# A change to a kernel

A Trainium2 kernel in raw Bass. Each change is traced through the code before it is run; then its result is given, and at the end why.

## The inputs

From the reference program:

~~~python
D_MODEL = 1024
BATCH = 1
SEQ = 256
DEPTH = 2
N_META = 16
Q_BLOCK = 128
GROUP_HEAD_DIM = 64
D_MIX = D_MODEL
ATTN_HEADS = 8
ATTN_HEAD_DIM = 64
D_ATTN = ATTN_HEADS * ATTN_HEAD_DIM
D_CONV = D_MIX // 4
D_SC = D_MIX - D_ATTN - D_CONV
CONV_KERNEL = 31
SC_KERNEL = 3
D_FF = 2816
FFN_KERNEL = 3
RMS_EPS = 1e-6
LN_EPS = 1e-5
IN_SPLITS = (D_ATTN, D_ATTN, D_ATTN, ATTN_HEADS,
             D_CONV, D_CONV,
             D_SC, D_SC, D_SC)
D_IN = sum(IN_SPLITS)
NEG_INF = -1e30
DEPTH_2 = 1
GRID_W = 64
CTX_LEN = 256
M_HEADS = 8
M_QK_DIM = 64
M_V_DIM = 128
M_QK = M_HEADS * M_QK_DIM
M_V = M_HEADS * M_V_DIM
M_CHUNK = 64
H_HEADS = 8
H_K_DIM = 128
H_V_DIM = 128
H_K = H_HEADS * H_K_DIM
H_V = H_HEADS * H_V_DIM
H_CHUNK = 16
FFN_HIDDEN = 2816
N_MOD = 9
EPS = 1e-6
PROJ_SIZES = (M_QK, M_QK, M_V, M_V, 2 * M_HEADS, 2 * M_HEADS,
              H_K, 2 * H_K, H_V, H_V, D_MODEL, D_MODEL)
_drawn_inputs = setup_inputs
def setup_inputs(seed=0):
    out = dict(first_inputs(seed))
    for name, value in second_inputs(seed + 1).items():
        if name != "x":
            out[name + "_2"] = value
    return out
def setup_inputs(seed=0):
    import zlib
    import numpy as np
    out = dict(_drawn_inputs(seed))
    spreads = {}
    factors = {'a_ln_b': 4.203,
     'ada_b_2': 4.217,
     'ffn1_norm_2': 5.877,
     'mix_norm_2': 4.338,
     'mlstm_norm_2': 61.347,
     'hgrn_lb_logits_2': 8.0,
     'hgrn_norm_2': 8.0,
     'ffn2_norm_2': 5.898}
    for name, (base, spread) in spreads.items():
        noise = np.random.default_rng([zlib.crc32(name.encode()), seed]).standard_normal(out[name].shape)
        drawn = base * np.exp(spread * noise) if base else spread * noise
        out[name] = jnp.asarray(drawn.astype(out[name].dtype))
    for name, factor in factors.items():
        out[name] = (out[name] * factor).astype(out[name].dtype)
    return out
~~~

## The kernel

This version passes the check below. Parts that the changes do not touch are left out, as marked.

~~~python
import itertools
from contextlib import ExitStack
import numpy as np
import concourse.bass as bass
from concourse import mybir
F32 = mybir.dt.float32
U8 = mybir.dt.uint8
ALU = mybir.AluOpType
ACT = mybir.ActivationFunctionType
AX_X = mybir.AxisListType.X
P = 128
D = 1024
KD = D // P
META = 16
SEQ = 256
T1 = META + SEQ
LAYERS = 2
# ... lines 18 to 21 left out
FF = 2816
KF = FF // P
SLOTS = 4
SK = KF // 2
# ... lines 26 to 32 left out
C_PRE, C_POST, C_HEAD, C_FPRE, C_FPOST, C_DWB, C_LNG, C_LNB, C_DW = 0, 8, 16, 24, 32, 40, 42, 44, 46
# ... lines 34 to 37 left out
NPAR = C_BF + 1
# ... lines 39 to 49 left out
        self.eng, self.places = eng, places
        self.count = {}
    def now(self, sem):
        return self.count.get(sem.name, 0)
    def skip(self, sem, n=1):
        self.count[sem.name] = self.count.get(sem.name, 0) + n
    def next(self, sem, n=1):
        self.skip(sem, n)
        return self.now(sem)
    def inc(self, sem, n=1):
        self.skip(sem, n)
        return n
# ... lines 62 to 66 left out
class Semaphores:
    def __init__(self, new):
        self.order_act = new("order_act")
        self.order_dve = new("order_dve")
        self.order_pool = new("order_pool")
# ... lines 72 to 116 left out
        self.ysq = new("ysq")
        self.h_new = new("h_new")
        self.tsum = new("tsum")
        self.wsum = new("wsum")
        self.prod = new("prod")
        self.snap = new("snap")
        self.cg_in = new("cg_in")
        self.cg_act = new("cg_act")
        self.first_sums = new("first_sums")
# ... lines 126 to 131 stand in the diff
        self.sg = new("sg")
        self.hid = new("hid")
# ... lines 134 to 136 left out
        self.sqc = new("sqc")
        self.cstat = new("cstat")
# ... lines 139 to 145 left out
        self.x2_ready = new("x2_ready")
# ... lines 147 to 186 left out
        self.at = new("at")
# ... lines 188 to 199 left out
        self.land = [new(f"land{r}") for r in range(SLOTS)]
        self.half = [new(f"half{r}") for r in range(SLOTS)]
        self.done = [new(f"done{r}") for r in range(SLOTS)]
        self.free = [new(f"free{b}") for b in range(8)]
def first_and_second_block(nc, a, out):
    places = {}
    ctx = ExitStack()
    with ctx:
        def sb(name, shape, dt=F32):
            return ctx.enter_context(nc.sbuf_tensor(name, shape, dt))
        S = Semaphores(lambda name: ctx.enter_context(nc.semaphore(name)))
        bank = [ctx.enter_context(nc.psum_tensor(f"bank{b}", [P, 512], F32)) for b in range(8)]
        W = [sb(f"W{r}", [P, SK, SW]) for r in range(SLOTS)]
# ... lines 213 to 223 left out
        H2 = sb("H2", [P, KD, 2 * SEQ])
        U = sb("U", [P, KD, 2 * SEQ])
        SQ = sb("SQ", [P, KD, 2 * SEQ])
        RS = sb("RS", [P, 2 * SEQ])
        LNT = sb("LNT", [P, 2 * SEQ])
        PLs = [sb(f"PL{l}", [P, NPAR]) for l in range(LAYERS)]
# ... lines 230 to 234 left out
        GATE = sb("GATE", [P, 3, KD, 2])
# ... lines 236 to 239 left out
        tri = sb("tri", [P, 2, P])
# ... lines 241 to 247 stand in the diff
                self.at = 0
            def __call__(self, *shape):
                n = int(np.prod(shape))
# ... lines 251 to 258 left out
        cut = Cut()
        XT = cut(5, D)
        CR = cut(P)
        cut = Cut()
        HID = cut(KF, T1)
        UU = HID[:, KF - KD:KF, :]
        Y = cut(KD, T1)
        Z = cut(2, 4, T1)
        CZ = cut(4, T1)
# ... lines 268 to 273 stand in the diff
        QA = cut(HEADS, T1)
# ... lines 275 to 290 left out
        cut.at = 0
        SP = [cut(384) for _ in range(3)]
# ... lines 293 to 296 left out
        cut.at = 0
# ... lines 298 to 300 left out
        cut = Cut()
        HID2 = cut(KF, 2 * SEQ)
# ... lines 303 to 308 stand in the diff
        HG = cut(HEADS, SEQ)
        MRG = cut(HEADS, SEQ)
        cut.at -= HEADS * SEQ
# ... lines 312 to 330 left out
        cut.at = HEADS * SEQ
# ... lines 332 to 352 left out
        cut.at = ARENA_WORDS - 4 * SW
# ... lines 354 to 356 left out
        SN = H1[:, :, :].rearrange("p a b -> p (a b)")[:, 0:8 * SEQ].rearrange("p (b i n) -> p b i n", b=2, i=4)
        WS = [SQ[:, 4 * b:4 * b + 4, :].rearrange("p i (k m) -> p i k m", k=4) for b in range(2)]
        CHAIN = ((0, 1, 7), (2, 3, 4))
        def token_halves(v):
            return v.rearrange("p k (c n j) -> p k n c j", c=2, n=2)
        def all_tokens(h, c):
            return token_halves(U[:, 4 * h:4 * h + 4, :])[:, :, c]
        def layer_tokens(h, c):
# ... lines 365 to 370 stand in the diff
        HHT = SQ[:, 4:8, :].rearrange("p a b -> p (a b)").rearrange("p (a b) -> p a b", a=KD)
# ... lines 372 to 392 left out
        def _(eng):
# ... lines 394 to 499 left out
            for g in range(2):
# ... lines 501 to 506 stand in the diff
            for i in range(PAIRS):
# ... lines 508 to 535 left out
        def _(eng):
# ... lines 537 to 543 left out
            mm = eng.matmul
            def take(b):
                eng.wait_ge(S.free[b], p.next(S.free[b]))
            eng.wait_ge(S.x_in, p.next(S.x_in, 128))
            widths = (P, P, META, P, P)
            for n, (t, half) in enumerate((t, half) for t in range(5) for half in range(2)):
                b, w = 4 + n % 4, widths[t]
                take(b)
                for k in range(4):
                    kk = 4 * half + k
# ... lines 554 to 565 left out
            def slot_fm(r, rhs, n, k=KD, tiles=2, m=P, wait_u=False, ready=S.u):
                eng.wait_ge(S.land[r], p.next(S.land[r], 16))
                for t in range(tiles):
                    b = 2 * (r % 2) + t
                    take(b)
                    for kk in range(k):
                        if wait_u and t == 0:
                            eng.wait_ge(ready, p.now(ready) - (KD - 1 - kk))
                        last = mm(bank[b][0:m, 0:n], W[r][:, kk, t * P:t * P + m], rhs(kk), start=kk == 0, stop=kk == k - 1)
                    sem = S.done[r] if t == tiles - 1 else S.half[r]
# ... lines 576 to 607 stand in the diff
# ... lines 608 to 614 left out
            def ada_columns(o, q):
                eng.wait_ge(S.ada_rows, p.next(S.ada_rows))
                for n in range(4):
                    last = mm(o[:, 2 * n:2 * n + 2], AR[:, q % 2, n * P:(n + 1) * P], SEL[:, :], start=True, stop=True,
                              skip_group_check=True)
                return last
            def mean_square(n, b=4, ready=S.sqa, full=S.stat, src=None):
                take(b)
                eng.wait_ge(ready, p.next(ready))
                mm(bank[b][:, 0:n], mean_d[:, :], SQ[:, 0, 0:n] if src is None else src, start=True, stop=True).then_inc(full, p.inc(full))
# ... lines 625 to 666 left out
            for l in range(LAYERS):
# ... lines 668 to 817 left out
                slot_fm(0, u1, T1, wait_u=True, ready=S.us)
# ... lines 819 to 848 stand in the diff
                return U[:, kk, :]
            def square_sum(n):
                stat(SQ, n, True, 1, ready=S.x2_ready)
# ... lines 852 to 878 left out
            def ffn(rhs, n, slot, extra=None):
                if not extra:
                    p.skip(S.u, KD)
                for g in range(11):
# ... lines 883 to 885 left out
                    elif g:
                        if g == 1:
# ... lines 888 to 896 stand in the diff
                    if extra:
# ... lines 898 to 919 stand in the diff
# ... lines 920 to 963 left out
            def align():
                eng.wait_ge(S.gf, p.next(S.gf))
                take(6)
                for d in range(2):
                    r = slice(64 + 32 * d, 64 + 32 * d + HEADS)
                    last = mm(bank[6][32 * d:32 * d + HEADS, :], ident[r, r], GF[r, :], start=True, stop=True,
                              skip_group_check=True)
# ... lines 971 to 1011 left out
                def sums(h):
                    eng.wait_ge(S.e_ready, p.next(S.e_ready))
                    if h == 0:
                        eng.wait_ge(S.c0, p.next(S.c0))
                    take(6)
                    take(7)
                    r0 = DH * h
                    for d in range(2):
                        for t in range(2):
                            blocks = [(0, 0), (2, 1)][t:t + 1]
                            if (d, t) == (0, 1):
                                blocks = [(1, 0)] + blocks
                            if (d, t) == (1, 0):
                                blocks = [(1, 1)] + blocks
                            last = group(bank[6 + d][:, t * VW:(t + 1) * VW],
                                         [(QW[r0:r0 + DH, d, t * P:(t + 1) * P], C0[r0:r0 + DH, d, :])] +
                                         [(EE[:, h, 3 * d + b, :], MV[:, s, h, :]) for b, s in blocks])
                    last.then_inc(S.num_full, p.inc(S.num_full))
# ... lines 1030 to 1122 left out
            def context(par):
                eng.wait_ge(S.qr, p.next(S.qr))
                eng.wait_ge(S.kc, p.next(S.kc, 2))
                for h in range(2):
                    take(6 + h)
                    for s_ in range(2):
                        last = group(bank[6 + h][:, s_ * SEQ:(s_ + 1) * SEQ],
                                     [(KK[par][:, 1, d, h, s_ * P:(s_ + 1) * P], QF[:, 1 - d, h, :]) for d in range(2)])
                last.then_inc(S.ct_full, p.inc(S.ct_full))
# ... lines 1132 to 1185 left out
        def _(eng):
            p = Count(eng, places)
            def fill(v, x):
                eng.memset(v, x).then_inc(S.order_pool, p.inc(S.order_pool))
                eng.wait_ge(S.order_pool, p.now(S.order_pool))
# ... lines 1191 to 1241 left out
            for l in range(LAYERS):
# ... lines 1243 to 1275 left out
                for n in range(18):
                    r = (2 + n) % 4
# ... lines 1278 to 1289 stand in the diff
                for n, src in enumerate((NGM[r, :], G4[r, 2, :])):
# ... lines 1291 to 1302 left out
        def _(eng):
# ... lines 1304 to 1335 left out
            def prepare(c):
                for k in range(KD):
                    if c != C_PRE or l:
# ... lines 1339 to 1355 stand in the diff
                r = (r + 1) % 4
                eng.wait_ge(S.done[r], p.next(S.done[r]))
                act(AR[:, q % 2, :], bank[b][:, :], ACT.Copy).then_inc(S.ada_rows, p.inc(S.ada_rows))
# ... lines 1359 to 1363 left out
            for l in range(LAYERS):
# ... lines 1365 to 1414 left out
                def mixed(pair):
                    eng.wait_ge(S.yt_full, p.next(S.yt_full))
                    act(YC[:, pair, :], bank[7][:, 0:T1], ACT.Copy).then_inc(S.order_act, p.inc(S.order_act))
                    eng.wait_ge(S.order_act, p.now(S.order_act))
                    eng.sem_inc(S.free[7], 1)
# ... lines 1420 to 1491 left out
                def up(g, r, first=False):
                    if first:
                        p.skip(S.z_used)
                    else:
                        eng.wait_ge(S.z_used, p.next(S.z_used))
                        for s in range(2):
                            for t in range(2):
                                tile(r + s, t, lambda b: act(Z[:, g, 2 * s + t, :], b[:, 0:T1], ACT.Copy), sem=S.z)
                    eng.wait_ge(S.cg, p.next(S.cg))
# ... lines 1501 to 1507 stand in the diff
                        for t in range(2):
                            c = C_FC + 2 * 2 * KF + s * KF + 2 * g + t
                            eng.wait_ge(S.zt, p.next(S.zt))
                            act(CZ[:, 2 * s + t, :], Z[:, g % 2, 2 * s + t, :], ACT.Copy, scale=PLs[l][:, c:c + 1]).then_inc(S.tap, p.inc(S.tap))
# ... lines 1512 to 1516 left out
                tables(LOG_EXP)
# ... lines 1518 to 1538 stand in the diff
                rstd(4, T1, RS[:, 0:T1], S.rs)
            for k in range(KD):
                eng.wait_ge(S.h_new, p.next(S.h_new))
                act(SQ[:, k, 0:SEQ], H2[:, k, 0:SEQ], ACT.Square).then_inc(S.sq, p.inc(S.sq))
# ... lines 1543 to 1567 left out
            def ffn(n, slot, i_norm, shift, extra=None):
# ... lines 1569 to 1577 left out
                tables(SILU)
# ... lines 1579 to 1585 stand in the diff
                        group(g, slot(g))
                    if extra:
# ... lines 1588 to 1597 stand in the diff
                eng.wait_ge(S.ada_full, p.next(S.ada_full))
# ... lines 1599 to 1771 left out
        def _(eng):
# ... lines 1773 to 1811 left out
            def add_up(m, ready, n=T1):
                eng.wait_ge(ready, p.next(ready))
                if m:
                    if m > 1:
                        eng.wait_ge(S.sqs, p.now(S.sqs))
                    sem = S.sqa if m == KD - 1 else S.sqs
                    tt(SQ[:, 0, 0:n], SQ[:, 0, 0:n], SQ[:, m, 0:n], ALU.add).then_inc(sem, p.inc(sem))
            def residual(last=False):
                n = SEQ if last else T1
                eng.wait_ge(S.rs, p.next(S.rs))
                for k in range(KD + 3):
# ... lines 1823 to 1826 left out
                    if 0 < k <= KD:
                        dst = H2[:, k - 1, 0:SEQ] if last else H1[:, k - 1, :]
# ... lines 1829 to 1860 left out
            def copy_parameters2(b):
# ... lines 1862 to 1876 left out
                tt(lv[:, 2], L[:, :, 0, :], lv[:, 0], ALU.subtract).then_inc(S.order_dve, p.inc(S.order_dve))
                eng.wait_ge(S.order_dve, p.now(S.order_dve))
                tt(lv[:, 3], L[:, :, 1, :], lv[:, 0], ALU.subtract).then_inc(S.order_dve, p.inc(S.order_dve))
                eng.wait_ge(S.order_dve, p.now(S.order_dve))
                ts(NB[:, :], P2[:, B_HF:B_HF + 16], -1.0, None, ALU.mult).then_inc(S.order_dve, p.inc(S.order_dve))
# ... lines 1882 to 1896 stand in the diff
                eng.reciprocal(LBC[:, 1, :], LBC[:, 1, :]).then_inc(S.order_dve, p.inc(S.order_dve))
                eng.wait_ge(S.order_dve, p.now(S.order_dve))
                tt(LBC[:, 0, :], LBC[:, 2, :], LBC[:, 1, :], ALU.mult).then_inc(S.order_dve, p.inc(S.order_dve))
                eng.wait_ge(S.order_dve, p.now(S.order_dve))
                ts(LBC[:, 1, :], LBC[:, 0, :], -1.0, 1.0, ALU.mult, ALU.add).then_inc(S.order_dve, p.inc(S.order_dve))
                eng.wait_ge(S.order_dve, p.now(S.order_dve))
                modulation(4, 0, 16, norm_at=(0,))
            def context_norm():
                eng.wait_ge(S.rsx, p.next(S.rsx))
                for k in range(KD):
                    stt(U[:, k, SEQ:2 * SEQ], H2[:, k, SEQ:2 * SEQ], GS[:, 0, k, 1:2], RSX, ALU.mult, ALU.mult).then_inc(S.un, p.inc(S.un))
# ... lines 1908 to 1914 left out
            def strip_half(r, t, h):
                return W[r][:, 4 * h:4 * h + 4, t * P:(t + 1) * P]
            def weight_sums(r, n):
# ... lines 1918 to 1924 left out
                tt(o[:, 3], strip_half(r, 0, 1), o[:, 1], ALU.subtract).then_inc(S.wsum, p.inc(S.wsum))
            def last_sums(r, n):
                o = WS[n % 2]
                eng.wait_ge(S.first_sums, p.next(S.first_sums))
# ... lines 1929 to 1945 stand in the diff
                if each:
                    each(0)
                eng.wait_ge(S.prod, p.next(S.prod))
                tt(dst(1).rearrange("p (a b) -> p a b", a=2), sn[:, 2:4, :],
                   bank[x][:, 0:w].unsqueeze(1).to_broadcast([P, 2, w]), ALU.add).then_inc(sem[1], p.inc(sem[1]))
                eng.wait_ge(sem[1], p.now(sem[1]))
                eng.sem_inc(S.free[x], 1)
                if each:
                    each(1)
            for l in range(LAYERS):
# ... lines 1956 to 2047 left out
                def up(g, n):
                    for i in range(4):
# ... lines 2050 to 2060 left out
                        stt(CZ[:, i, 2:], Z[:, g, i, 0:T1 - 2], w(0), CZ[:, i, 2:], ALU.mult, ALU.add).then_inc(sem, p.inc(sem))
                        eng.wait_ge(sem, p.now(sem))
                    eng.wait_ge(S.sg, p.next(S.sg))
                    tt(HID[:, bass.ds(n * 2, 2), :], SG[:, :, :], CZ[:, 2:4, :], ALU.mult).then_inc(S.hid, p.inc(S.hid))
                    eng.wait_ge(S.hid, p.now(S.hid))
# ... lines 2066 to 2072 stand in the diff
                                return par(C_FC + tap * 2 * KF + s * KF + 2 * g + t)
                            eng.wait_ge(S.tap, p.next(S.tap))
                            stt(CZ[:, i, 1:], Z[:, g % 2, i, 0:T1 - 1], w(1), CZ[:, i, 1:], ALU.mult, ALU.add).then_inc(S.order_dve, p.inc(S.order_dve))
                            eng.wait_ge(S.order_dve, p.now(S.order_dve))
                            sem = S.cg if i == 1 else S.order_dve
                            stt(CZ[:, i, 2:], Z[:, g % 2, i, 0:T1 - 2], w(0), CZ[:, i, 2:], ALU.mult, ALU.add).then_inc(sem, p.inc(sem))
# ... lines 2079 to 2087 left out
                token_sums(layer_tokens, [TBL[:, i] for i in range(4)])
                last_sums(2, 0)
                up(1, 1)
# ... lines 2091 to 2102 stand in the diff
                eng.wait_ge(S.free[b], p.now(S.free[b]))
# ... lines 2104 to 2126 left out
            def ffn(n, slot, i_norm, extra=None):
# ... lines 2128 to 2132 left out
                def group(g, r, m):
# ... lines 2134 to 2138 left out
                    for t in range(2):
# ... lines 2140 to 2142 left out
                        tt(HID2[:, m + t, 0:n], SG2[:, g % 2, t, 0:n], bank[b][:, 0:n], ALU.mult).then_inc(S.free[b], p.inc(S.free[b]))
                        eng.wait_ge(S.free[b], p.now(S.free[b]))
                    eng.sem_inc(S.hid, p.inc(S.hid))
                    eng.sem_inc(S.sg2, p.inc(S.sg2))
                def strassen_group(g):
# ... lines 2148 to 2154 stand in the diff
                        if t == 0:
                            eng.wait_ge(S.cg_act, p.next(S.cg_act))
                        sem = S.hid if t else S.order_dve
                        x, y, o = SG2[:, g % 2, t, 0:n], CU[:, t, 0:n], HID2[:, 2 * g + t, 0:n]
                        if extra:
                            x, y = (v.rearrange("p (n c j) -> p n c j", n=2, c=2) for v in (x, y))
# ... lines 2161 to 2167 stand in the diff
                    token_sums(all_tokens, [TB[:, i].rearrange("p k (c j) -> p k c j", c=2) for i in range(4)])
                else:
                    token_sums(latent_tokens, [TBF[:, i] for i in range(4)])
                for g in range(11):
# ... lines 2172 to 2178 left out
                    if extra:
                        p.skip(S.done[3])
                        p.skip(S.done[0])
# ... lines 2182 to 2201 stand in the diff
            norm(2 * SEQ, 1)
# ... lines 2203 to 2522 left out
~~~

## The check

Each version is built for the chip and then run in the instruction-level simulator with its race detector on. The run must end, and the outputs must be finite and agree with the reference within bounds. A version can fail by a data race, a semaphore race, a deadlock, NaN or inf, wrong values, a read of memory that it has not written, or a refusal by the build. The simulator fills memory that was never written with NaN and refuses most reads of bytes that still belong to an earlier tile.

## Change 1, to the kernel above

~~~diff
--- before.py
+++ after.py
@@ -126,6 +126,7 @@
         self.zt = new("zt")
         self.tap = new("tap")
         self.ws_free = new("ws_free")
+        self.part = new("part")
         self.z = new("z")
         self.z_used = new("z_used")
         self.cg = new("cg")
@@ -241,7 +242,7 @@
         lmask = sb("lmask", [P, 7, P], U8)
         HIB = sb("HIB", [P, D])
         SQC, SQX, RSX = HIB[:, 0:SEQ], HIB[:, SEQ:2 * SEQ], HIB[:, 2 * SEQ:3 * SEQ]
-        ARENA_WORDS = 20400
+        ARENA_WORDS = 20736
         arena = sb("arena", [P, ARENA_WORDS])
         class Cut:
             def __init__(self):
@@ -268,6 +269,10 @@
         SG = cut(2, T1)
         TMP = cut(T1)
         TBL = cut(4, 4, T1 // 2)
+        cut.at = KF * T1 + KD * T1
+        TDL = cut(3, SK, T1 // 2)
+        WDL = cut(4, SK, P)
+        CDL = cut(2, T1)
         SNL = cut(8, T1 // 2).rearrange("p (b i) n -> p b i n", b=2)
         cut.at = KF * T1 + KD * T1
         cut.at = KF * T1
@@ -303,6 +308,8 @@
         SG2 = cut(2, 2, 2 * SEQ)
         TB = cut(4, 4, SEQ)
         CU = cut(2, 2 * SEQ)
+        cut.at = KF * 2 * SEQ
+        TD = cut(3, SK, SEQ)
         BIASES = cut.at = ARENA_WORDS - 4 * SW - 2 * D - 512
         VB, OB, KB = cut(D), cut(D), cut(512)
         cut = Cut()
@@ -365,6 +372,17 @@
             return U[:, 4 * h:4 * h + 4, c * (T1 // 2):(c + 1) * (T1 // 2)]
         def latent_tokens(h, c):
             return U[:, 4 * h:4 * h + 4, c * P:(c + 1) * P]
+        def both_sequences(h, c):
+            return HID2[:, SK * h:SK * (h + 1), :].rearrange("p k (c n j) -> p k n c j", c=2, n=2)[:, :, c]
+        def latent_hidden(h, c):
+            return HID2[:, SK * h:SK * (h + 1), c * P:(c + 1) * P]
+        def layer_hidden(h, c):
+            return HID[:, SK * h:SK * (h + 1), c * (T1 // 2):(c + 1) * (T1 // 2)]
+        u_flat = U[:, :, :].rearrange("p a b -> p (a b)")
+        q_flat = SQ[:, 2:KD, :].rearrange("p a b -> p (a b)")
+        WD = [v[:, i * SK * P:(i + 1) * SK * P].rearrange("p (k m) -> p k m", k=SK) for v in (u_flat, q_flat) for i in range(2)]
+        CD = u_flat[:, 2 * SK * P:2 * SK * P + 4 * SEQ].rearrange("p (a b) -> p a b", a=2)
+        TDF = TD.rearrange("p i k n -> p (i k n)")[:, 0:3 * SK * P].rearrange("p (i k n) -> p i k n", i=3, k=SK)
         TBF = TB.rearrange("p i k n -> p (i k n)")[:, 0:16 * P].rearrange("p (i k n) -> p i k n", i=4, k=4)
         SNF = SN.rearrange("p b i n -> p (b i n)")[:, 0:8 * P].rearrange("p (b i n) -> p b i n", b=2, i=4)
         HMT = SQ[:, 0:4, :].rearrange("p a b -> p (a b)").rearrange("p (a b) -> p a b", a=KD)
@@ -501,6 +519,7 @@
                 for d in range(2):
                     eng.dma_start(W[3][:, 0:KD, 64 * g + 32 * d:64 * g + 32 * d + 8],
                                   strip(w_mix, M_IF + 16 * g + 8 * d, n=8)).then_inc(S.land[3], p.inc(S.land[3], 16))
+            eng.wait_ge(S.x2_ready, p.next(S.x2_ready))
             for dst, c, n in ((KB, M_K, 512), (VB, M_V, D), (OB, M_O, D)):
                 eng.dma_start(dst, a["mix_b_in_2"][0, c:c + n].partition_broadcast(P)).then_inc(S.mb, p.inc(S.mb, 16))
             eng.dma_start(HIB[:, :], a["mix_b_in_2"][0, R_I:R_I + D].partition_broadcast(P)).then_inc(S.hib, p.inc(S.hib, 16))
@@ -576,32 +595,58 @@
                     last.then_inc(sem, p.inc(sem))
             def u1(kk):
                 return U[:, kk, 0:T1]
-            def seven_products(r, n, w, tokens, sums):
-                x, y, z = CHAIN[r % 2]
-                raw = lambda t, h: lambda k: W[r][:, 4 * h + k, t * P:(t + 1) * P]
-                summed = lambda i: lambda k: WS[n % 2][:, i, k, :]
-                mixed = lambda i: lambda k: sums[:, i, k, :]
-                token = lambda h, c: lambda k: tokens(h, c)[:, k]
-                def product(o, left, right, fresh=True):
-                    for k in range(4):
-                        last = mm(o, left(k), right(k), start=fresh and k == 0, stop=k == 3, skip_group_check=True)
+            def seven_products(chain, kt, w, slots, left, right, sums, ready=(1, 0, 0), fresh_tokens=False, hidden=False):
+                x, y, z = CHAIN[chain]
+                def product(o, a, b, adds=False, release=()):
+                    for k in range(kt):
+                        last = mm(o, a(k), b[:, k], start=not adds and k == 0, stop=k == kt - 1, skip_group_check=True)
+                        if k < len(release):
+                            last.then_inc(S.done[release[k]], p.inc(S.done[release[k]]))
                     return last
-                eng.wait_ge(S.land[r], p.next(S.land[r], 16))
+                def summed_tokens():
+                    if fresh_tokens:
+                        eng.wait_ge(S.tsum, p.next(S.tsum))
+                def strip_half(t, h):
+                    if len(slots) == 2:
+                        return lambda k: W[slots[h]][:, k, t * P:(t + 1) * P]
+                    return lambda k: W[slots[0]][:, kt * h + k, t * P:(t + 1) * P]
+                def sums_of(i):
+                    return lambda k: left(i)[:, k]
+                eng.wait_ge(S.land[slots[0]], p.next(S.land[slots[0]], 16))
+                if hidden:
+                    eng.wait_ge(S.hid, p.now(S.hid) - 5)
                 take(x)
-                product(bank[x][:, 0:w], raw(0, 0), token(0, 0)).then_inc(S.prod, p.inc(S.prod))
+                product(bank[x][:, 0:w], strip_half(0, 0), right(0, 0)).then_inc(S.prod, p.inc(S.prod))
+                if len(slots) == 2:
+                    eng.wait_ge(S.land[slots[1]], p.next(S.land[slots[1]], 16))
+                if hidden:
+                    eng.wait_ge(S.hid, p.now(S.hid))
                 take(y)
-                product(bank[y][:, 0:w], raw(0, 1), token(1, 0))
+                product(bank[y][:, 0:w], strip_half(0, 1), right(1, 0))
                 take(z)
-                eng.wait_ge(S.wsum, p.next(S.wsum))
-                product(bank[z][:, 0:w], summed(0), mixed(0)).then_inc(S.prod, p.inc(S.prod))
+                eng.wait_ge(S.wsum, p.next(S.wsum, ready[0]))
+                summed_tokens()
+                product(bank[z][:, 0:w], sums_of(0), sums(0)).then_inc(S.prod, p.inc(S.prod))
+                if ready[1]:
+                    eng.wait_ge(S.wsum, p.next(S.wsum, ready[1]))
+                summed_tokens()
                 eng.wait_ge(S.snap, p.next(S.snap))
-                product(bank[x][:, 0:w], summed(1), mixed(1), False).then_inc(S.prod, p.inc(S.prod))
-                product(bank[y][:, w:2 * w], raw(1, 1), mixed(3)).then_inc(S.done[r], p.inc(S.done[r]))
+                product(bank[x][:, 0:w], sums_of(1), sums(1), True).then_inc(S.prod, p.inc(S.prod))
+                summed_tokens()
+                product(bank[y][:, w:2 * w], strip_half(1, 1), sums(3)).then_inc(S.prod, p.inc(S.prod))
+                if ready[2]:
+                    eng.wait_ge(S.wsum, p.next(S.wsum, ready[2]))
                 eng.wait_ge(S.snap, p.next(S.snap))
-                product(bank[z][:, 0:w], summed(3), token(1, 1), False).then_inc(S.prod, p.inc(S.prod))
+                product(bank[z][:, 0:w], sums_of(3), right(1, 1), True, slots).then_inc(S.prod, p.inc(S.prod))
+                summed_tokens()
                 eng.wait_ge(S.snap, p.next(S.snap))
-                product(bank[x][:, 0:w], summed(2), mixed(2), False).then_inc(S.prod, p.inc(S.prod))
+                product(bank[x][:, 0:w], sums_of(2), sums(2), True).then_inc(S.prod, p.inc(S.prod))
                 p.skip(S.snap)
+            def strip_products(r, n, w, tokens, sums):
+                seven_products(r % 2, 4, w, (r,), lambda i: WS[n % 2][:, i], tokens, lambda i: sums[:, i])
+            def down_products(n, w, slots, left, hidden, sums):
+                seven_products(n % 2, SK, w, slots, left, hidden,
+                               lambda i: hidden(0, 1) if i == 2 else sums[:, min(i, 2)], (1, 1, 2), n == 0, True)
             def ada_products(b, r):
                 take(b)
                 for half in range(2):
@@ -819,30 +864,13 @@
                 slot_fm(1, u1, T1)
                 eng.wait_ge(S.tsum, p.next(S.tsum))
                 for n in range(18):
-                    seven_products((2 + n) % 4, n, T1 // 2, layer_tokens, TBL)
+                    strip_products((2 + n) % 4, n, T1 // 2, layer_tokens, TBL)
                 p.skip(S.hid, 11)
-                def down(j, n):
-                    for half in range(2):
-                        r = 2 * j + half
-                        eng.wait_ge(S.land[r], p.next(S.land[r], 16))
-                        eng.wait_ge(S.hid, p.now(S.hid) - (1 - half))
-                        for t in range(2):
-                            b = 2 * j + t
-                            if half == 0:
-                                take(b)
-                            for kk in range(SK):
-                                last = mm(bank[b][:, 0:n], W[r][:, kk, t * P:(t + 1) * P], HID[:, half * SK + kk, 0:n],
-                                          start=half == 0 and kk == 0, stop=half == 1 and kk == SK - 1,
-                                          skip_group_check=True)
-                            if half == 1 and t == 0:
-                                last.then_inc(S.half[r], p.inc(S.half[r]))
-                        last.then_inc(S.done[r], p.inc(S.done[r]))
-                down(0, T1)
-                down(1, T1)
-                if l:
-                    mean_square(SEQ, 5, S.sqc, S.cstat, SQC)
-                down(0, T1)
-                down(1, T1)
+                for n in range(4):
+                    j = 2 * (n % 2)
+                    down_products(n, T1 // 2, (j, j + 1), lambda i: WDL[:, i], layer_hidden, TDL)
+                    if l and n == 1:
+                        mean_square(SEQ, 5, S.sqc, S.cstat, SQC)
                 mean_square(T1)
             p.leave("modulated")
             def u2(kk):
@@ -888,9 +916,9 @@
                             eng.wait_ge(S.tsum, p.next(S.tsum))
                         for i in range(2):
                             if extra:
-                                seven_products(r + i, 2 * g + i, SEQ, all_tokens, TB)
+                                strip_products(r + i, 2 * g + i, SEQ, all_tokens, TB)
                             else:
-                                seven_products(r + i, 2 * g + i, P, latent_tokens, TBF)
+                                strip_products(r + i, 2 * g + i, P, latent_tokens, TBF)
                     else:
                         slot_fm(r, rhs, n, wait_u=g == 0)
                         slot_fm((r + 1) % 4, rhs, n)
@@ -898,22 +926,11 @@
                         extra(g)
                 p.skip(S.hid, 11)
                 for u in range(4):
-                    for half in range(2):
-                        r = (slot(11 + u) + half) % 4
-                        eng.wait_ge(S.land[r], p.next(S.land[r], 16))
-                        eng.wait_ge(S.hid, p.now(S.hid) - (1 - half))
-                        for t in range(2):
-                            b = 2 * (u % 2) + t
-                            if half == 0:
-                                take(b)
-                            for kk in range(SK):
-                                last = mm(bank[b][:, 0:n], W[r][:, kk, t * P:(t + 1) * P],
-                                          HID2[:, half * SK + kk, 0:n],
-                                          start=half == 0 and kk == 0, stop=half == 1 and kk == SK - 1,
-                                          skip_group_check=True)
-                            if half == 1 and t == 0:
-                                last.then_inc(S.half[r], p.inc(S.half[r]))
-                        last.then_inc(S.done[r], p.inc(S.done[r]))
+                    r = slot(11 + u)
+                    if extra:
+                        down_products(u, SEQ, (r, (r + 1) % 4), lambda i: WD[i], both_sequences, TD)
+                    else:
+                        down_products(u, P, (r, (r + 1) % 4), lambda i: WD[i], latent_hidden, TDF)
                     if extra and u < 3:
                         extra(11 + u)
             def ada_turn(q):
@@ -1278,12 +1295,21 @@
                     part = lambda t, h: W[r][:, 4 * h:4 * h + 4, t * P:(t + 1) * P]
                     eng.wait_ge(S.land[r], p.next(S.land[r], 16))
                     if n > 1:
-                        eng.wait_ge(S.prod, p.next(S.prod, 5))
+                        eng.wait_ge(S.prod, p.next(S.prod, 6))
                     eng.tensor_tensor(WS[n % 2][:, 0], part(1, 0), part(1, 1), ALU.add).then_inc(S.order_pool, p.inc(S.order_pool))
                     eng.wait_ge(S.order_pool, p.now(S.order_pool))
                     eng.tensor_tensor(WS[n % 2][:, 2], part(0, 0), part(1, 0), ALU.subtract).then_inc(S.first_sums, p.inc(S.first_sums))
                     eng.wait_ge(S.first_sums, p.now(S.first_sums))
-                p.skip(S.prod, 10)
+                p.skip(S.prod, 12 + 24)
+                if l:
+                    fill(SQC, 0.0)
+                    for k in range(KD):
+                        x = H2[:, k, SEQ:2 * SEQ]
+                        eng.tensor_tensor(SQX, x, x, ALU.mult).then_inc(S.order_pool, p.inc(S.order_pool))
+                        eng.wait_ge(S.order_pool, p.now(S.order_pool))
+                        sem = S.sqc if k == KD - 1 else S.order_pool
+                        eng.tensor_tensor(SQC, SQC, SQX, ALU.add).then_inc(sem, p.inc(sem))
+                        eng.wait_ge(sem, p.now(sem))
             eng.wait_ge(S.gate_exp, p.next(S.gate_exp))
             for d in range(2):
                 r = slice(32 * d, 32 * d + HEADS)
@@ -1339,17 +1365,13 @@
                         eng.wait_ge(S.h_new, p.next(S.h_new))
                     act(UU[:, k, :], H1[:, k, :], ACT.Copy, scale=PLs[l][:, c + k:c + k + 1]).then_inc(S.u, p.inc(S.u))
                     act(SQ[:, k, 0:T1], H1[:, k, :], ACT.Square).then_inc(S.sq, p.inc(S.sq))
-            def snapshots(r, n, w, kept):
-                x, y, z = CHAIN[r % 2]
-                sn = kept[:, n % 2]
-                eng.wait_ge(S.prod, p.next(S.prod))
-                act(sn[:, 0, :], bank[x][:, 0:w], ACT.Copy).then_inc(S.snap, p.inc(S.snap))
-                eng.wait_ge(S.prod, p.next(S.prod))
-                act(sn[:, 3, :], bank[z][:, 0:w], ACT.Copy).then_inc(S.snap, p.inc(S.snap))
-                eng.wait_ge(S.prod, p.next(S.prod))
-                act(sn[:, 1, :], bank[x][:, 0:w], ACT.Copy).then_inc(S.snap, p.inc(S.snap))
-                eng.wait_ge(S.done[r], p.next(S.done[r]))
-                act(sn[:, 2, :], bank[y][:, w:2 * w], ACT.Copy).then_inc(S.snap, p.inc(S.snap))
+            def snapshots(chain, w, sn, slots):
+                x, y, z = CHAIN[chain]
+                for r in slots:
+                    p.skip(S.done[r])
+                for i, b, c in ((0, x, 0), (3, z, 0), (1, x, 0), (2, y, w)):
+                    eng.wait_ge(S.prod, p.next(S.prod))
+                    act(sn[:, i, :], bank[b][:, c:c + w], ACT.Copy).then_inc(S.snap, p.inc(S.snap))
                 p.skip(S.prod, 2)
             def ada_rows(b, r, q):
                 p.skip(S.done[r % 4])
@@ -1501,7 +1523,7 @@
                     act(SG[:, :, :], CZ[:, 0:2, :], ACT.Silu).then_inc(S.sg, p.inc(S.sg))
                 def up_products(g):
                     for s in range(2):
-                        snapshots((2 * g + 2) % 4 + s, 2 * (g - 2) + s, T1 // 2, SNL)
+                        snapshots(s, T1 // 2, SNL[:, s], ((2 * g + 2) % 4 + s,))
                         if s:
                             eng.wait_ge(S.cg, p.next(S.cg))
                             act(SG[:, :, :], CZ[:, 0:2, :], ACT.Silu).then_inc(S.sg, p.inc(S.sg))
@@ -1518,21 +1540,18 @@
                 if l:
                     eng.wait_ge(S.par2_ready, p.next(S.par2_ready))
                     act(LBC[:, 2:4, :], LBC[:, 2:4, :], ACT.Exp).then_inc(S.sig, p.inc(S.sig))
-                for i in range(2):
-                    for j in range(2):
-                        p.skip(S.done[2 * j])
-                        r = 2 * j + 1
-                        for t in range(2):
-                            sem = S.done[r] if t else S.half[r]
-                            eng.wait_ge(sem, p.next(sem))
-                            b = 2 * j + t
-                            m = i * 4 + 2 * j + t
-                            act(SQ[:, m, 0:T1], bank[b][:, 0:T1], ACT.Square).then_inc(S.ysq, p.inc(S.ysq))
-                            act(Y[:, m, :], bank[b][:, 0:T1], ACT.Copy, scale=PLs[l][:, C_FPOST + m:C_FPOST + m + 1]).then_inc(S.order_act, p.inc(S.order_act))
-                            eng.wait_ge(S.order_act, p.now(S.order_act))
-                            eng.sem_inc(S.free[b], 1)
-                    if l and i == 0:
+                for n in range(4):
+                    j = 2 * (n % 2)
+                    snapshots(n % 2, T1 // 2, SNL[:, n % 2], (j, j + 1))
+                    for t in range(2):
+                        m = 2 * n + t
+                        eng.wait_ge(S.part, p.next(S.part))
+                        act(SQ[:, m, 0:T1], CDL[:, t, :], ACT.Square).then_inc(S.ysq, p.inc(S.ysq))
+                        act(Y[:, m, :], CDL[:, t, :], ACT.Copy, scale=PLs[l][:, C_FPOST + m:C_FPOST + m + 1]).then_inc(S.order_act, p.inc(S.order_act))
+                        eng.wait_ge(S.order_act, p.now(S.order_act))
+                    if l and n == 1:
                         rstd(5, SEQ, RSX, S.rsx, full=S.cstat)
+                    if l and n == 2:
                         for k in range(KD):
                             eng.wait_ge(S.un, p.next(S.un))
                             act(U[:, k, SEQ:2 * SEQ], U[:, k, SEQ:2 * SEQ], ACT.Identity, bias=MOD[:, 0, k, 1:2]).then_inc(S.uc, p.inc(S.uc))
@@ -1579,7 +1598,7 @@
                 for g in range(11):
                     if g:
                         for i in range(2):
-                            snapshots(slot(g) + i, 2 * g + i, n // 2, SN if extra else SNF)
+                            snapshots((slot(g) + i) % 2, n // 2, (SN if extra else SNF)[:, i], (slot(g) + i,))
                         eng.wait_ge(S.cg_in, p.next(S.cg_in))
                         act(SG2[:, g % 2, :, 0:n], SG2[:, g % 2, :, 0:n], ACT.Silu).then_inc(S.cg_act, p.inc(S.cg_act))
                     else:
@@ -1588,10 +1607,7 @@
                         extra(g)
                 for u in range(4):
                     r = slot(11 + u)
-                    p.skip(S.done[r])
-                    r = (r + 1) % 4
-                    p.skip(S.half[r])
-                    p.skip(S.done[r])
+                    snapshots(u % 2, n // 2, (SN if extra else SNF)[:, u % 2], (r, (r + 1) % 4))
                     if extra and u < 3:
                         extra(11 + u)
             def ada_turn(q):
@@ -1882,15 +1898,6 @@
                 eng.wait_ge(S.order_dve, p.now(S.order_dve))
                 ts(MQB[:, :], P2[:, B_MQ:B_MQ + 4], DH ** -0.5, None, ALU.mult).then_inc(S.par2_ready, p.inc(S.par2_ready))
             def context():
-                eng.memset(SQC, 0.0).then_inc(S.order_dve, p.inc(S.order_dve))
-                eng.wait_ge(S.order_dve, p.now(S.order_dve))
-                for k in range(KD):
-                    x = H2[:, k, SEQ:2 * SEQ]
-                    tt(SQX, x, x, ALU.mult).then_inc(S.order_dve, p.inc(S.order_dve))
-                    eng.wait_ge(S.order_dve, p.now(S.order_dve))
-                    sem = S.sqc if k == KD - 1 else S.order_dve
-                    tt(SQC, SQC, SQX, ALU.add).then_inc(sem, p.inc(sem))
-                    eng.wait_ge(sem, p.now(sem))
                 eng.wait_ge(S.sig, p.next(S.sig))
                 tt(LBC[:, 1, :], LBC[:, 2, :], LBC[:, 3, :], ALU.add).then_inc(S.order_dve, p.inc(S.order_dve))
                 eng.wait_ge(S.order_dve, p.now(S.order_dve))
@@ -1929,17 +1936,41 @@
                 tt(o[:, 1], o[:, 0], strip_half(r, 0, 0), ALU.subtract).then_inc(S.order_dve, p.inc(S.order_dve))
                 eng.wait_ge(S.order_dve, p.now(S.order_dve))
                 tt(o[:, 3], strip_half(r, 0, 1), o[:, 1], ALU.subtract).then_inc(S.wsum, p.inc(S.wsum))
-            def assemble(r, n, w, kept, dst, sem, each=None):
-                x, y, z = CHAIN[r % 2]
-                sn = kept[:, n % 2]
-                p.skip(S.done[r])
+            def down_token_sums(hidden, o, i):
+                if i == 0:
+                    ins = tt(o[:, 0], hidden(0, 1), hidden(0, 0), ALU.subtract)
+                elif i == 1:
+                    ins = tt(o[:, 1], hidden(1, 1), o[:, 0], ALU.subtract)
+                elif i == 2:
+                    ins = tt(o[:, 2], hidden(1, 0), o[:, 1], ALU.subtract)
+                else:
+                    ins = tt(hidden(0, 1), hidden(1, 1), hidden(0, 1), ALU.subtract)
+                ins.then_inc(S.tsum, p.inc(S.tsum))
+                eng.wait_ge(S.tsum, p.now(S.tsum))
+            def down_sums(n, slots, o, hidden=None, sums=None):
+                a = lambda t, h: W[slots[h]][:, :, t * P:(t + 1) * P]
+                steps = ((0, a(1, 0), a(1, 1), ALU.add), (1, o(0), a(0, 0), ALU.subtract),
+                         (3, a(0, 1), o(1), ALU.subtract), (2, a(0, 0), a(1, 0), ALU.subtract))
+                for r in slots:
+                    eng.wait_ge(S.land[r], p.next(S.land[r], 16))
+                for i, (to, x, y, op) in enumerate(steps):
+                    if n == 0 and i < 3:
+                        down_token_sums(hidden, sums, i)
+                    tt(o(to), x, y, op).then_inc(S.wsum, p.inc(S.wsum))
+                    eng.wait_ge(S.wsum, p.now(S.wsum))
+                if n == 0:
+                    down_token_sums(hidden, sums, 3)
+            def assemble(chain, w, sn, dst, sem, slots, each=None):
+                x, y, z = CHAIN[chain]
+                for r in slots:
+                    p.skip(S.done[r])
                 for b in (x, y, z):
                     p.skip(S.free[b])
                 eng.wait_ge(S.snap, p.next(S.snap, 4))
                 tt(dst(0)[:, 0:w], sn[:, 0, :], bank[y][:, 0:w], ALU.add).then_inc(S.order_dve, p.inc(S.order_dve))
                 eng.wait_ge(S.order_dve, p.now(S.order_dve))
                 eng.sem_inc(S.free[y], 1)
-                eng.wait_ge(S.prod, p.next(S.prod, 4))
+                eng.wait_ge(S.prod, p.next(S.prod, 5))
                 tt(dst(0)[:, w:2 * w], sn[:, 1, :], bank[z][:, 0:w], ALU.add).then_inc(sem[0], p.inc(sem[0]))
                 eng.wait_ge(sem[0], p.now(sem[0]))
                 eng.sem_inc(S.free[z], 1)
@@ -2066,7 +2097,7 @@
                 def up_products(g):
                     for s in range(2):
                         n = 2 * (g - 2) + s
-                        assemble((2 + n) % 4, n, T1 // 2, SNL, lambda t: Z[:, g % 2, 2 * s + t, :], (S.zt, S.zt))
+                        assemble(s, T1 // 2, SNL[:, s], lambda t: Z[:, g % 2, 2 * s + t, :], (S.zt, S.zt), ((2 + n) % 4,))
                         for t in range(2):
                             i = 2 * s + t
                             def w(tap):
@@ -2091,12 +2122,19 @@
                 last_sums(3, 1)
                 for g in range(2, 11):
                     up_products(g)
-                if l:
-                    context()
-                for m in range(KD):
+                for n in range(4):
+                    j = 2 * (n % 2)
+                    down_sums(n, (j, j + 1), lambda i: WDL[:, i], layer_hidden, TDL)
+                    if l and n == 1:
+                        context()
+                    for m in range(2 * n - 2, 2 * n):
+                        if m >= 0:
+                            add_up(m, S.ysq)
+                    if l and n == 2:
+                        context_norm()
+                    assemble(n % 2, T1 // 2, SNL[:, n % 2], lambda t: CDL[:, t, :], (S.part, S.part), (j, j + 1))
+                for m in range(6, 8):
                     add_up(m, S.ysq)
-                    if l and m == 3:
-                        context_norm()
                 residual(l > 0)
             def free(b, ins):
                 ins.then_inc(S.free[b], p.inc(S.free[b]))
@@ -2148,7 +2186,7 @@
                     r = slot(g)
                     kept = SN if extra else SNF
                     weight_sums(r + 1, 2 * g + 1)
-                    assemble(r, 2 * g, n // 2, kept, lambda t: SG2[:, g % 2, t, 0:n], (S.order_dve, S.cg_in))
+                    assemble(r % 2, n // 2, kept[:, 0], lambda t: SG2[:, g % 2, t, 0:n], (S.order_dve, S.cg_in), (r,))
                     if g < 10:
                         weight_sums(slot(g + 1), 2 * g + 2)
                     def hidden(t):
@@ -2161,7 +2199,7 @@
                             o = o.rearrange("p (c n j) -> p n c j", c=2, n=2)
                         tt(o, x, y, ALU.mult).then_inc(sem, p.inc(sem))
                         eng.wait_ge(sem, p.now(sem))
-                    assemble(r + 1, 2 * g + 1, n // 2, kept, lambda t: CU[:, t, 0:n], (S.order_dve, S.order_dve), hidden)
+                    assemble((r + 1) % 2, n // 2, kept[:, 1], lambda t: CU[:, t, 0:n], (S.order_dve, S.order_dve), (r + 1,), hidden)
                 eng.wait_ge(S.u, p.now(S.u))
                 if extra:
                     eng.wait_ge(S.uc, p.next(S.uc, KD))
@@ -2182,20 +2220,26 @@
                 if extra:
                     extra()
                 no_squares(n)
+                kept = SN if extra else SNF
                 for u in range(4):
                     r = slot(11 + u)
-                    p.skip(S.done[r])
-                    r = (r + 1) % 4
-                    for t in range(2):
-                        b = 2 * (u % 2) + t
-                        sem = S.done[r] if t else S.half[r]
-                        eng.wait_ge(sem, p.next(sem))
+                    slots = (r, (r + 1) % 4)
+                    if extra:
+                        down_sums(u, slots, lambda i: WD[i], both_sequences, TD)
+                    else:
+                        down_sums(u, slots, lambda i: WD[i], latent_hidden, TDF)
+                    def update(t):
                         for c in range(n // SEQ):
                             x = H2[:, 2 * u + t, c * SEQ:(c + 1) * SEQ]
-                            ins = stt(x, bank[b][:, c * SEQ:(c + 1) * SEQ], GATE[:, i_norm, 2 * u + t, c:c + 1], x, ALU.mult, ALU.add)
-                        ins.then_inc(S.free[b], p.inc(S.free[b]))
-                        eng.wait_ge(S.free[b], p.now(S.free[b]))
+                            y = CD[:, t, 0:n]
+                            if extra:
+                                x = x.rearrange("p (n j) -> p n j", n=2)
+                                y = y.rearrange("p (n c j) -> p c n j", n=2, c=2)[:, c]
+                            ins = stt(x, y, GATE[:, i_norm, 2 * u + t, c:c + 1], x, ALU.mult, ALU.add)
+                        ins.then_inc(S.order_dve, p.inc(S.order_dve))
+                        eng.wait_ge(S.order_dve, p.now(S.order_dve))
                         add_square(H2[:, 2 * u + t, 0:n], n)
+                    assemble(u % 2, n // 2, kept[:, u % 2], lambda t: CD[:, t, 0:n], (S.order_dve, S.order_dve), slots, update)
                 eng.memset(tick[:, 0:1], 0.0).then_inc(S.x2_ready, p.inc(S.x2_ready))
                 eng.wait_ge(S.x2_ready, p.now(S.x2_ready))
             ffn(2 * SEQ, lambda g: 1, 0, lambda: modulation(8, 16, 48, norm_at=(1,), gate_at=(0, 1)))
~~~

### Trace

1. Hunks in order.
- Semaphore `part` added. Arena grows 20400→20736 words. `TDL`, `WDL`, `CDL` are cut at 8160 and `SNL` moves behind them. `TD` is cut at 11264.
- New views: `both_sequences`, `latent_hidden`, `layer_hidden`, `WD` in U and SQ, `CD` in U, `TDF`.
- The bias loads wait on `x2_ready`.
- PE: `seven_products` is generalised. The down projections use it with kt=11, banks (0,1,7) and (2,3,4), and in-product `done` increments.
- Pool: prod step 5→6, skip 12+24, and the context squares into SQC/SQX.
- ACT: `snapshots` is reshaped and the down evacuation reads CDL.
- DVE: `down_sums`, `down_token_sums`, new `assemble` arguments, `context` moved to n=1 and `context_norm` to n=2. The ffn update goes through CD.

2. Do the layer cuts fit? TDL takes 3·11·136=4488 words (8160..12648), WDL 5632 (..18280), CDL 544 (..18824) and SNL 1088 (..19912), below 20736. TD takes 8448 words (11264..19712). WD is 1408 words per piece, so 2816 in U, and CD's 1024 ends at 3840 of 4096. The SQ part is 2816 of 6·512=3072. Growth is 1344 bytes; the full SBUF total cannot be formed from the printed lines.

3. Is the algebra right for down? Weights: o0=A10+A11, o1=o0−A00, o3=A01−o1, o2=A00−A10. Tokens: o0=B01−B00, o1=B11−o0, o2=B10−o1, and in place B01←B11−B01. `min(i, 2)` sends index 3 to o2, and index 2 goes to `hidden(0, 1)`. Bank x holds M1, then M1+M6, then +M7. Bank y holds M2 and A11·(B10−T2). Bank z holds M5, then M5+M3. `assemble` forms M1+M2, M1+M6+M5+M3, and sn[2], sn[3] each plus x. These are the four Winograd blocks. The in-place block is written only at n=0, and nothing later reads the raw B01.

4. `prod` counts. PE now increments six times: x, z, x, y, z, x. ACT waits 1..4, then skips 2. DVE waits base+5 and then base+6. In a layer there are 22 sets, 132 increments. Pool waits 16·6=96 and skips 36, total 132. For n=2, Pool waits base+6, the end of set 0; for n=17 it waits base+96, the end of set 15, which used the same WS half.

5. `snap` counts and PSUM hazards. PE waits 1 before adding to x, 2 before adding to z, 3 before the last x product, and skips the fourth. ACT's fourth copy reads y while PE is in z or x. DVE reads y only after snap 4, z after prod 5, and x after prod 6. The start on y[w:2w] clears bank bits, but y[0:w] is complete and receives no further add. The next set takes each bank through `free`.

6. Do the early `done` increments free W too soon? At k=0 and k=1 of the z product, `done` of slots 0 and 1 goes up. Matmuls complete in order, as the Trainium skill states on the TensorE page, so raw strip reads are behind it. DVE's reads of W are covered by waits 1+1+2=4 on `wsum`. The last x product reads only WD/WDL and tokens.

7. Do TDL and WDL overwrite live data? They cover Z, CZ, SG, TMP and TBL. DVE reaches `down_sums(0)` after the final `prod` wait of strip 17, after `tap`, and after `sg` in `up_products`. In the second block, TD covers SG2, TB and CU, and DVE has consumed all six products there too. WD replaces tokens in U and the WS halves in SQ under the same wait.

8. Weight sums for set n+1 overwrite WDL in place. DVE writes them after `assemble` n waited `prod` 6, so PE has finished reading. Token sums: n==0 gives `tsum` increments 0,1,2,3, and PE takes four single waits before T1, T2, T4 and T3. `hid` is waited `now-5` for the first product: six groups give 12 rows, covering half 0's 11.

9. CDL reuse: ACT reads `CDL[:, t]` twice. Before `assemble(1)` DVE runs add_up(0) and add_up(1), waiting `ysq`, and snap 4 of set 1 follows ACT's `order_act` waits. n=2 and n=3 repeat this with m=2..5, and m=6,7 follow the loop. `part` rises 2 per set and ACT waits 2.

10. Can the moved context work deadlock? DVE at n=1 needs `sig`, issued by ACT before its loop. ACT's `rstd(5...)` needs `cstat`, which PE sends after set 1 once Pool's `sqc` arrives. DVE's `context_norm` at n=2 needs `rsx`, sent by ACT after set 1's `part`. ACT waits `un` only after its set 2 snapshots and `part`. `assemble(2)` follows `context_norm` and needs those snapshots, which ACT issues before waiting `un`. PE's mean uses bank 5, outside both chains. No cycle.

11. Pool's squares: `fill` writes SQC with a wait, each multiply is waited, and each add is waited through `order_pool` or `sqc`. Both operands are SBUF, and mult/add suit GpSimd. DVE no longer increments `sqc`, so the semaphore has one writer.

12. Bias loads: with the two-tile strip width SW=256, BIASES starts at 20736−1024−2560=17152, inside TD (..19712). The added `x2_ready` wait puts the loads after the first ffn's last `assemble`, closing that overlap.

13. Is DVE's `land` count right in the layer? `down_sums` does `eng.wait_ge(S.land[r], p.next(S.land[r], 16))`, while the layer strips go through `last_sums`, which has no land count, and `assemble` skips only `done`. A short count would let DVE read W before the DMA lands, a data race. Lines 1956–2047 and 2079–2087 and the Count methods at 62–66 are left out, so this remains open.

14. Shapes: `both_sequences` gives [P,11,2,128], while `o[:, 0]` of TD is [P,11,256]. `token_sums` receives TB explicitly reshaped, but TD is not. Element counts and order agree (2816 each), and three free dimensions fit. PE already streams [2,128] into 256 columns. Whether the builder compares shapes for `tensor_tensor` is not shown, and the Trainium skill does not say.

15. ffn update: `assemble` writes CD in half-then-sequence order. `"p (n c j) -> p c n j"` at `[:, c]` restores sequence c against x as (n j). Both are [P,2,128], and GATE column c matches. Without `extra`, n=256 and the order is plain.

16. Weighing: arithmetic, counts, bank order and buffer reuse close on printed lines. Two points stay open: the DVE land base (a race if short) and the unreshaped TD (a refusal if checked). The riskiest new access is DVE's read of W in the layer's `down_sums`; its `land` wait closes it if the base count is right. Forecast: a narrow pass.

Verdict before the run: it passes the check (chance of passing: 57 in 100).

### Result

The version failed with a data race.

~~~text
RaceCondition: Single-core race (core 0)
READ(W0) without proper synchronization with prior op WRITE(W0) that updates land0 to 592, but this READ only waited on land0 >= 576. The prior op is SDMA packets on HWDGE queue of SP (qSPDynamicHW) engines 0,1,2,3,4,5,6,7,8,9,10,11,12,13,14,15 (#77 on engine 0).
Prior Instruction I-175 :  SP DMACopy wait:S[done0]>=13 out=[dt.float32@W0_set:[[2816, 128], [256, 11], [1, 256]]] in=[dt.float32@in_ffn_w_down_dram_set:[[1024, 128], [131072, 11], [1, 256]]] queue=qSPDynamicHW mode=Copy oob_is_err=True cce_op=AluOpType.bypass single_packet=False ant_dge_precooked=True  update:S[land0]+=16
Current Instruction I-12812 : DVE TensorTensor wait:S[tsum]>=2 out=[dt.float32@arena_set+12648:[[20736, 128], [1, 1408]]] in=[dt.float32@W0_set+128:[[2816, 128], [256, 11], [1, 128]], dt.float32@W1_set+128:[[2816, 128], [256, 11], [1, 128]]] op=AluOpType.add  update:S[wsum]++1
~~~

## Trying a fix

Step 13 found it. The read is `down_sums(0)` in layer 0 on W0 at +128; its load raises `land0` to 592, yet only 576 was ordered. PE counts `land` itself, so a signal after its two waits orders DVE without a left-out base.

~~~diff
--- before.py
+++ after.py
@@ -128,4 +128,5 @@
         self.ws_free = new("ws_free")
         self.part = new("part")
+        self.down_in = new("down_in")
         self.z = new("z")
         self.z_used = new("z_used")
@@ -623,5 +624,7 @@
                     eng.wait_ge(S.hid, p.now(S.hid))
                 take(y)
-                product(bank[y][:, 0:w], strip_half(0, 1), right(1, 0))
+                last = product(bank[y][:, 0:w], strip_half(0, 1), right(1, 0))
+                if hidden:
+                    last.then_inc(S.down_in, p.inc(S.down_in))
                 take(z)
                 eng.wait_ge(S.wsum, p.next(S.wsum, ready[0]))
@@ -1952,6 +1955,5 @@
                 steps = ((0, a(1, 0), a(1, 1), ALU.add), (1, o(0), a(0, 0), ALU.subtract),
                          (3, a(0, 1), o(1), ALU.subtract), (2, a(0, 0), a(1, 0), ALU.subtract))
-                for r in slots:
-                    eng.wait_ge(S.land[r], p.next(S.land[r], 16))
+                eng.wait_ge(S.down_in, p.next(S.down_in))
                 for i, (to, x, y, op) in enumerate(steps):
                     if n == 0 and i < 3:
~~~

The second product follows both of PE's `land` waits, so its completion covers both slots in either block. It needs only `hid` and banks already freed, never `wsum`, so no cycle forms. PE adds one and DVE takes one per set, and DVE's `land` counts return to those of the passing version. One more semaphore is used. The main risk is a second fault hidden in the second block, such as the SP wait on `x2_ready` or `TD` shapes. Chance of passing: 66 in 100.

The patched version passed the check.

The run confirms that a signal behind PE's two `land` waits orders DVE's reads; it was not run on a chip. "It needs only `hid` and banks already freed" is false: the second product also needs both loads and everything earlier on PE. The patch closes the race but orders more than needed, giving up the overlap of a set's weight sums with PE's first two products. DVE's base could be mended before the layer's down loop instead; the amount depends on left-out lines.

## Why change 1 failed

A wait on a load's own semaphore orders a read after that load only if its target includes that load's own increments. The code gives each engine its own tally in `next` and `skip`, and the Trainium skill's DMA page says that only the full increment of 16 shows that the data landed. The message shows that the `land` wait in `down_sums(0)` asked for less than 592. Before the change only PE read down weights, behind its own wait; `last_sums` was covered by Pool's `first_sums`. On a chip, sums of stale weights were possible. Not run on a chip.

The trace in hindsight. Step 13 named the race, then left it open. It pointed at left-out lines; `now`, `skip` and `next` are printed and show that each engine's `next` and `skip` move only its own tally. `last_sums` has no land wait, `assemble` skips `done` and `free` but not `land`, and no added line skips `land`. Slot 0 carries `slot_fm(0, ...)` and strips n=2, 6, 10 and 14, five loads, so DVE's base was short by at least 80 there unless a left-out line counts them. The 576 in the message need not be DVE's own target: Pool waits for the load of strip 14, and `first_sums` carries that to DVE. Step 13's "skips only `done`" is false. Step 16 forecast a pass without that sum.

Step 6 covers when DVE has finished reading W, not whether the load had landed before it began. Step 14's unreshaped `TD` was no fault: the patched version keeps it and passes. The numbers recounted in steps 2, 4 and 12 hold.

To carry over. When an engine gains a wait on a semaphore that it counts privately, add up every earlier increment it neither waited for nor skipped, slot by slot, and compare with the target. A wait whose target is too low can pass before the new load has landed, and it does not order the read after that load.
